# A change to a kernel

A Trainium2 kernel in Tile. Each change is traced through the code before it is run; then its result is given, and at the end why.

## The inputs

From the reference program:

~~~python
D_MODEL = 1024
BATCH = 1
SEQ = 512
DEPTH = 1
MEM_LEN = 256
HG_HEADS = 4
HG_DK = 128
HG_DV = 128
HG_WIDTH = HG_HEADS * HG_DV
HG_CHUNK = 64
SG_GROUPS = 4
SG_DIM = 128
SG_WIDTH = SG_GROUPS * SG_DIM
SG_CHUNK = 128
MIX_WIDTH = HG_WIDTH + SG_WIDTH
IN_WIDTH = 4 * HG_WIDTH + 2 * SG_WIDTH
X_HEADS = 4
X_HEAD_DIM = D_MODEL // X_HEADS
D_FF = 2816
ALPHA = (2.0 * DEPTH) ** 0.25
BETA = (8.0 * DEPTH) ** -0.25
LN_EPS = 1e-5
GRID_W = 64
CTX_LEN = 256
D_BRANCH = D_MODEL // 2
NA_HEAD_DIM = 64
NA_HEADS = D_BRANCH // NA_HEAD_DIM
WIN_ROWS = 8
WIN_COLS = 16
Q_COLS = 16
BAND_COLS = min(Q_COLS + WIN_COLS, GRID_W)
SHORT_CONV_W = 3
CONF_CONV_W = 31
N_BRANCH = 3
EPS = 1e-6
NEG_INF = -1e30
A_Q = 0 * D_BRANCH
A_K = 1 * D_BRANCH
A_V = 2 * D_BRANCH
A_Z = 3 * D_BRANCH
B_B = 4 * D_BRANCH
B_C = 5 * D_BRANCH
B_V = 6 * D_BRANCH
B_Z = 7 * D_BRANCH
C_GLU = 8 * D_BRANCH
C_Z = 10 * D_BRANCH
GATES = 11 * D_BRANCH
D_IN = GATES + N_BRANCH * D_MODEL
_drawn_inputs = setup_inputs
def setup_inputs(seed=0):
    out = dict(first_inputs(seed))
    for name, value in second_inputs(seed + 1).items():
        if name != "x":
            out[name + "_2"] = value
    return out
def setup_inputs(seed=0):
    import zlib
    import numpy as np
    out = dict(_drawn_inputs(seed))
    spreads = {}
    factors = {'ln1_b': 3.6,
     'hg_norm_g': 3.753,
     'sg_ln_g': 5.224,
     'sg_ln_b': 8.0,
     'sg_b_s': 3.923,
     'ln2_b': 4.285,
     'mem_ln_g': 8.0,
     'mem_ln_b': 8.0,
     'ln3_b': 4.113,
     'ln4_b': 4.294,
     'ctx_2': 3.162,
     'q_norm_g_2': 8.0,
     'k_norm_g_2': 8.0,
     'rpb_2': 41.192,
     'conv_conf_b_2': 8.0,
     'ln_conf_g_2': 6.695,
     'ln_conf_b_2': 26.2}
    for name, (base, spread) in spreads.items():
        noise = np.random.default_rng([zlib.crc32(name.encode()), seed]).standard_normal(out[name].shape)
        drawn = base * np.exp(spread * noise) if base else spread * noise
        out[name] = __import__('jax').numpy.asarray(drawn.astype(out[name].dtype))
    for name, factor in factors.items():
        out[name] = (out[name] * factor).astype(out[name].dtype)
    return out
~~~

## The kernel

This version passes the check below. Parts that the changes do not touch are left out, as marked.

~~~python
from contextlib import ExitStack
import numpy as np
import concourse.bass as bass
import concourse.tile as tile
from concourse import mybir
F32 = mybir.dt.float32
F32R = mybir.dt.float32r
I32 = mybir.dt.int32
U8 = mybir.dt.uint8
AF = mybir.ActivationFunctionType
ALU = mybir.AluOpType
AX = mybir.AxisListType
PSUM = bass.MemoryType.PSUM
P = 128
T = 512
NT = 4
D = 1024
KD = 8
FF = 2816
KF = 22
ALPHA = 2.0 ** 0.25
LN_EPS = 1e-5
EPS2 = 1e-6
NEG = -1e30
COLS = [
    ("lb0", 4), ("lb1", 4), ("hgn", 1), ("qn", 1), ("kn", 1), ("cs", 12), ("cw", 124),
    ("cb", 4), ("lcg", 4), ("lcb", 4), ("ng", 8), ("c", 16), ("ba", 24),
]
COL = {}
# ... lines 30 to 33 left out
NCOL = _o
def weight_order():
    o = [("wgu1", f, i) for f in range(1, KF) for i in range(2)]
    half = lambda name, nk: [(name, n, c) for n in range(2) for c in range(nk // 2)]
    four = lambda name: [(name, c) for c in range(4)]
    o += half("wd1", KF) + four("w_v")
    o += [("w_in_f", m) for m in (4, 5, 6, 7, 0, 1, 2, 3)] + four("w_iv") + [("w_in_f", m) for m in range(8, 16)]
    o += [("xa_k", m) for m in range(KD)] + half("w_out", KD)
    o += [("xa_v", n, c) for n in range(2) for c in range(4)] + [("xa_q", m) for m in range(KD)] + half("xa_o", KD)
    o += [("wgu2", f, i) for f in range(KF) for i in range(2)] + half("wd2", KF)
    o += four("w2_k") + four("w2_v")
    o += [("w2_glu", m) for m in range(8)] + [("w2_b", m) for m in range(16)]
    def gates(b):
        r = []
        for j in range(KD):
            r.append(("w2_gate" + b, j))
            if j % 2 == 0:
                r.append(("w2_out" + b, j // 2))
        return r
    o += gates("b") + [("w2_cz", m) for m in range(4)] + four("w2_v") + four("w2_k") + four("w2_q")
    o += [("w2_az", m) for m in range(4)] + gates("c")
    o += [("w2_gatea", 0)]
    for j in range(KD):
        o += [("w2_gatea", j + 1)] if j + 1 < KD else []
        o += [("w2_outa", j // 2)] if j % 2 == 0 else []
    return o + half("w_o", KD)
def program(tc, io, tap=None, stage=99):
    nc = tc.nc
    V, S, G, TE, SY = nc.vector, nc.scalar, nc.gpsimd, nc.tensor, nc.sync
    with ExitStack() as es:
        pool = lambda name, bufs, **kw: es.enter_context(tc.tile_pool(name=name, bufs=bufs, **kw))
        cst = pool("cst", 1)
        wr = pool("wr", 4)
        ws = pool("ws", 4)
        a8 = pool("a8", 18)
        tp = pool("tp", 5)
        sm = pool("sm", 4)
        pa = pool("pa", 4, space=PSUM)
        pb = pool("pb", 4, space=PSUM)
        cnt = [0]
        def nm(s):
            cnt[0] += 1
            return f"{s}{cnt[0]}"
        def slot(dt=F32, shape=(P, 4, T)):
            return a8.tile(list(shape), dt, tag="a8", name=nm("a"))
        def tmp(w=T, dt=F32):
            return tp.tile([P, w], dt, tag="t", name=nm("t"))
        def small(w, tag="s"):
            return sm.tile([P, w], F32, tag=f"{tag}{w}", name=nm("s"))
        def bankA():
            return pa.tile([P, T], F32, tag="A", name=nm("pA"))
        def bankB():
            return pb.tile([P, T], F32, tag="B", name=nm("pB"))
        f32 = lambda ap: ap.bitcast(F32)
        blk = lambda ap, i: ap[:, i * P:(i + 1) * P]
        quad = lambda ap: ap.rearrange("p (j t) -> p j t", j=4)
        active = []
        def spawn(gen):
            if next(gen, active) is not active:
                active.append(gen)
        def tick():
            for g in list(active):
                if next(g, active) is active:
                    active.remove(g)
        def drain():
            while active:
                tick()
        def split(src, hi, lo):
            S.copy(out=hi, in_=src)
            V.tensor_sub(out=lo, in0=src, in1=f32(hi))
        def chunk(src):
            raw = wr.tile([P, 1024], F32, tag="wr", name=nm("wr"))
            SY.dma_start(out=raw, in_=src)
            hi = ws.tile([P, 1024], F32R, tag="wh", name=nm("wh"))
            lo = ws.tile([P, 1024], F32R, tag="wl", name=nm("wl"))
            split(raw, hi, lo)
            return hi, lo
        order = weight_order()
        ready = []
        used = [0]
        AHEAD = 1
        def use(name, *idx):
            i = used[0]
            assert order[i] == (name, *idx), (order[i], name, idx)
            used[0] += 1
            while len(ready) < min(len(order), i + 1 + AHEAD):
                n, *ix = order[len(ready)]
                ready.append(chunk(io[n][tuple(ix)]))
            w = ready[i]
            ready[i] = None
            return w
        def mm3(ps, lh, ll, rh, rl, first, last):
            TE.matmul(ps, lh, rh, start=first, stop=False)
            TE.matmul(ps, lh, rl, start=False, stop=False)
            TE.matmul(ps, ll, rh, start=False, stop=last)
        class Pair:
            def __init__(self, n, w=T):
                self.n = n
                self.per = 4 * T // w
                m = -(-n // self.per)
                self.h = [slot(F32R, (P, self.per, w)) for _ in range(m)]
                self.l = [slot(F32R, (P, self.per, w)) for _ in range(m)]
            def hi(self, k):
                return self.h[k // self.per][:, k % self.per]
            def lo(self, k):
                return self.l[k // self.per][:, k % self.per]
        class Order:
            def __init__(self, x, order):
                self.x, self.order = x, order
            def hi(self, k):
                return self.x.hi(self.order[k])
            def lo(self, k):
                return self.x.lo(self.order[k])
        def feat(ps, w, x, n=KD, w0=0):
            h, l = w
            for k in range(n):
                c = slice(w0 + k * P, w0 + (k + 1) * P)
                mm3(ps, h[:, c], l[:, c], x.hi(k), x.lo(k), k == 0, k == n - 1)
                if k % 4 == 3:
                    tick()
        def feat_halves(pss, wcs, x):
            for i in range(2):
                c = slice(i * T // 2, (i + 1) * T // 2)
                if i == 1:
                    drain()
                for ps, (h, l) in zip(pss, wcs):
                    for k in range(KD):
                        mm3(ps[:, c], blk(h, k), blk(l, k), x.hi(k)[:, c], x.lo(k)[:, c], k == 0, k == KD - 1)
                    tick()
        def tok(ps, w, j, x, k, t, first, last):
            h, l = w
            c = slice(j * T, (j + 1) * T)
            s = slice(t * P, (t + 1) * P)
            mm3(ps, x.hi(k)[:, s], x.lo(k)[:, s], h[:, c], l[:, c], first, last)
        def tok_proj(name, idx, x, evac, nt=NT, bank=bankA):
            wcs = [use(name, *idx, c) for c in range(4)]
            for t in range(nt):
                ps = bank()
                for k in range(KD):
                    tok(ps, wcs[k // 2], k % 2, x, k, t, k == 0, k == KD - 1)
                    if k % 4 == 3:
                        if k == KD - 1:
                            evac(t, ps)
                        tick()
        def keep(dst):
            return lambda t, ps: S.copy(out=dst[:, t], in_=ps)
        def rstd(var, eps, n=1, scale=1.0):
            w, y, t = small(n), small(n), small(n)
            V.tensor_scalar(out=w, in0=var, scalar1=float(0.5 * scale), scalar2=float(0.5 * eps), op0=ALU.mult, op1=ALU.add)
            V.tensor_scalar(out=y.bitcast(I32), in0=w.bitcast(I32), scalar1=1, scalar2=None, op0=ALU.logical_shift_right)
            V.tensor_scalar(out=y.bitcast(I32), in0=y.bitcast(I32), scalar1=-1.0, scalar2=float(1597463007 - (1 << 22) - (1 << 31)), op0=ALU.mult, op1=ALU.add)
            for _ in range(3):
                if n == 1:
                    V.scalar_tensor_tensor(out=t, in0=y, scalar=w, in1=y, op0=ALU.mult, op1=ALU.mult)
                else:
                    V.tensor_mul(out=t, in0=y, in1=y)
                    V.tensor_mul(out=t, in0=t, in1=w)
                V.scalar_tensor_tensor(out=y, in0=t, scalar=1.5, in1=y, op0=ALU.subtract, op1=ALU.mult)
            return y
        def mean_var(parts):
            st = sm.tile([P, len(parts), 6], F32, tag=f"st{len(parts)}", name=nm("st"))
            for i, p in enumerate(parts):
                V.bn_stats(out=st[:, i], in_=p)
            mv = small(2, "mv")
            V.bn_aggr(out=mv, in_=st)
            return mv
        col = cst.tile([P, NCOL], F32, name="col")
        cc = lambda n, i=0, w=1: col[:, COL[n][0] + i:COL[n][0] + i + w]
        ident = cst.tile([P, P], F32, name="ident")
        masks = cst.tile([P, 6, P], U8, name="masks")
        ones = cst.tile([P, P], F32, name="ones")
        neg = cst.tile([P, 3, 32], F32, name="neg")
        lbt = cst.tile([P, 5, 4], F32, name="lbt")
        cs = cst.tile([P, 16], F32, name="cs")
        adaT = cst.tile([P, 24, 2], F32, name="adaT")
        modA = cst.tile([P, 2, KD], F32, name="modA")
        cwh = cst.tile([P, COL["cw"][1]], F32, name="cwh")
        def rows(*names):
            r = slot(F32, (P, 2, D))
            for i, n in enumerate(names):
                G.dma_start(out=r[:, i], in_=io[n].partition_broadcast(P))
            return r
        r01, r23 = slot(F32, (P, 2, D)), slot(F32, (P, 2, D))
        R = [r01[:, 0], r01[:, 1], r23[:, 0], r23[:, 1]]
        stats = {}
        def half_stats(t, n, r):
            if n == 0:
                stats[t] = sm.tile([P, 2, 6], F32, tag="stR", name=nm("st"))
            V.bn_stats(out=stats[t][:, n], in_=r)
        def normalise(r, st, eps, gb):
            mv = small(2, "mv")
            V.bn_aggr(out=mv, in_=st)
            rs = rstd(mv[:, 1:2], eps)
            V.scalar_tensor_tensor(out=r, in0=r, scalar=mv[:, 0:1], in1=gb[:, 0], op0=ALU.subtract, op1=ALU.mult)
            V.scalar_tensor_tensor(out=r, in0=r, scalar=rs, in1=gb[:, 1], op0=ALU.mult, op1=ALU.add)
        def to_feat(xs, x, t, scale=None, bias=None, bank=bankA):
            s = slice(t * P, (t + 1) * P)
            for half in range(2):
                ps = bank()
                for j in range(4):
                    TE.transpose(blk(ps, j), blk(xs, half * 4 + j), ident)
                if x.per == 4:
                    oh, ol = x.h[half][:, :, s], x.l[half][:, :, s]
                else:
                    oh, ol = x.h[0][:, half * 4:half * 4 + 4, s], x.l[0][:, half * 4:half * 4 + 4, s]
                if scale is None:
                    split(quad(ps), oh, ol)
                else:
                    raw = tmp()
                    for j in range(4):
                        k = half * 4 + j
                        S.activation(out=blk(raw, j), in_=blk(ps, j), func=AF.Identity, scale=scale(k), bias=bias(k))
                    split(quad(raw), oh, ol)
        def residual_norm(name, eps):
            gb = rows(name + "_g", name + "_b")
            box = []
            def finish(t):
                normalise(R[t], stats[t], eps, gb)
                yield
                yield
                if not box:
                    box.append(Pair(KD))
                to_feat(R[t], box[0], t)
            return box, finish
        def add_to(scale):
            def evac(t, n, ps):
                r = R[t][:, n * T:(n + 1) * T]
                V.scalar_tensor_tensor(out=r, in0=ps, scalar=scale, in1=r, op0=ALU.mult, op1=ALU.add)
                half_stats(t, n, r)
            return evac
        def down(name, x, nk, evac, finish=None, between=None):
            nch = nk // 2
            last = 3
            for n in range(2):
                bank = bankA if n == 0 else bankB
                pss = [bank() for _ in range(NT)]
                outer = nch if n == 0 else nch - last
                for c in range(outer):
                    wc = use(name, n, c)
                    for t in range(NT):
                        for j in range(2):
                            k = 2 * c + j
                            tok(pss[t], wc, j, x, k, t, k == 0, k == nk - 1)
                        if t % 2:
                            tick()
                if n == 0:
                    for t in range(NT):
                        evac(t, n, pss[t])
                    if between:
                        between()
                else:
                    wcs = [use(name, n, c) for c in range(outer, nch)]
                    for t in range(NT):
                        for i, wc in enumerate(wcs):
                            for j in range(2):
                                k = 2 * (outer + i) + j
                                tok(pss[t], wc, j, x, k, t, k == 0, k == nk - 1)
                        tick()
                        evac(t, n, pss[t])
                        if finish:
                            spawn(finish(t))
        def ffn(i, x, norm, first, inject=None, between=None):
            gs = [(slot(F32R), slot(F32R)) for _ in range(5)]
            gx = slot(F32R)
            class GP:
                def hi(self, k):
                    return gs[k // 4][0][:, k % 4] if k < 20 else gx[:, k - 20]
                def lo(self, k):
                    return gs[k // 4][1][:, k % 4] if k < 20 else gx[:, k - 18]
            g = GP()
            def act(f, pg, pu):
                s = tmp()
                S.activation(out=s, in_=pg, func=AF.Silu)
                V.tensor_mul(out=s, in0=s, in1=pu)
                split(s, g.hi(f), g.lo(f))
            for f in range(first(x, act), KF):
                pg, pu = bankA(), bankA()
                feat(pg, use("wgu" + i, f, 0), x)
                feat(pu, use("wgu" + i, f, 1), x)
                act(f, pg, pu)
                if inject:
                    inject(f)
            box, finish = norm()
            down("wd" + i, g, KF, add_to(0.5 / ALPHA), finish, between)
            return box
        def load_start(x, act):
            xr = [slot(F32), slot(F32)]
            wt = [[], []]
            for half in range(2):
                for i in range(2):
                    raw = wr.tile([P, T], F32, tag="wr", name=nm("w0"))
                    SY.dma_start(out=raw, in_=io["wgu1"][0, i, :, half * T:(half + 1) * T])
                    if half == 0:
                        wt[i] = [ws.tile([P, 1024], F32R, tag=g, name=nm(g)) for g in ("wh", "wl")]
                    c = slice(half * T, (half + 1) * T)
                    split(raw, wt[i][0][:, c], wt[i][1][:, c])
                for k in range(4 * half, 4 * half + 4):
                    raw = xr[half][:, k % 4]
                    SY.dma_start(out=raw, in_=io["xT"][k])
                    split(raw, x.hi(k), x.lo(k))
            pss = [bankA() for _ in range(2)]
            for k in range(KD):
                for ps, (h, l) in zip(pss, wt):
                    mm3(ps, blk(h, k), blk(l, k), x.hi(k), x.lo(k), k == 0, k == KD - 1)
            act(0, *pss)
            return 1
        def halves_start(x, act):
# ... lines 341 to 344 left out
            return 2
        oml, lb = lbt[:, 3], lbt[:, 4]
        def load_rest(f):
            if f == 4:
                for n, dst in (("cols", col), ("ident", ident), ("neg", neg)):
# ... lines 350 to 368 left out
        acc = {}
        def conditioning(n, half):
            w = slot()
            SY.dma_start(out=w.rearrange("p (c j) n -> p c (j n)", c=2), in_=io["w_ada"][n, 2 * half:2 * half + 2].rearrange("c p f -> p c f"))
# ... lines 373 to 396 left out
        def dump():
            drain()
            for t in range(NT):
                SY.dma_start(out=io["out"][t * P:(t + 1) * P], in_=R[t])
        EPS1 = LN_EPS / ALPHA ** 2
        box = ffn("1", Pair(KD), lambda: residual_norm("ln1", EPS1), load_start, load_rest)
        if stage == 1:
            return dump()
        tick()
        x1 = box[0]
# ... lines 407 to 410 left out
        G.dma_start(out=wst, in_=io["sg_wT"])
        tri = tmp(P)
        G.dma_start(out=tri, in_=io["tri"])
        V.tensor_mul(out=wst, in0=wst, in1=tri[:, None, :].to_broadcast([P, 4, P]))
        mraw = slot(F32, (P, 6, P))
        G.dma_start(out=mraw, in_=io["masks"])
        G.tensor_copy(out=masks, in_=mraw)
        vs = slot()
        def sg_norm(t, ps):
            vt = vs[:, t]
            S.activation(out=vt, in_=ps, func=AF.Gelu_apprx_tanh)
# ... lines 422 to 433 left out
        tok_proj("w_v", (), x1, sg_norm)
        FA, KA, QA, VA, GA = (slot() for _ in range(5))
        done = []
        def recur(g):
            two = lambda a: a[:, 2 * g:2 * g + 2].rearrange("p h t -> p (h t)")
            F, K, Q = two(FA), two(KA), two(QA)
            W = 2 * T
# ... lines 441 to 534 left out
            for e in range(2):
# ... lines 536 to 538 left out
                S.activation(out=QA[:, 2 * g + e], in_=pt, func=AF.Identity, scale=cc("hgn"))
        def both():
            yield from recur(0)
            yield from recur(1)
# ... lines 543 to 548 left out
        for h in range(4):
            S.activation(out=FA[:, h], in_=FA[:, h], func=AF.Ln, scale=oml[:, h:h + 1], bias=lb[:, h:h + 1])
        def raw_proj(dst, m0, g):
            ps = bankA()
            feat(ps, use("w_in_f", m0 + g), x1)
            S.copy(out=dst[:, g], in_=ps)
# ... lines 555 to 559 left out
        tok_proj("w_iv", (), x1, keep(VA))
# ... lines 561 to 565 left out
        mx = Pair(KD, 256)
        def memory(t):
            m = wr.tile([P, D], F32, tag="wr", name=nm("mem"))
            G.dma_start(out=m, in_=io["mem"][t * P:(t + 1) * P])
            st = sm.tile([P, 2, 6], F32, tag="stR", name=nm("st"))
            for n in range(2):
                V.bn_stats(out=st[:, n], in_=m[:, n * T:(n + 1) * T])
            normalise(m, st, LN_EPS, mgb)
            yield
            to_feat(m, mx, t, bank=bankB)
        mgb = rows("mem_ln_g", "mem_ln_b")
# ... lines 577 to 603 left out
        box, finish = residual_norm("ln2", EPS1)
        down("w_out", Order(xo, (0, 1, 4, 5, 6, 7, 2, 3)), KD, add_to(1.0 / ALPHA), finish)
        if stage == 2:
            return dump()
        vm = [slot(F32R, (P, 2, D)) for _ in range(2)]
        for n in range(2):
            tok_proj("xa_v", (n,), mx, lambda t, ps: split(ps, vm[0][:, t, n * T:(n + 1) * T], vm[1][:, t, n * T:(n + 1) * T]), nt=2)
        drain()
        x2 = box[0]
        qx = Pair(KD)
        ox = Pair(KD)
        def attend(h):
            ph = slot(F32, (P, 4, 256))
            for u in range(2):
                ps = bankB()
                for t in (2 * u, 2 * u + 1):
                    s = slice(t * P, (t + 1) * P)
                    o = ps[:, (t % 2) * 256:(t % 2 + 1) * 256]
                    for j in range(2):
                        k = 2 * h + j
                        mm3(o, qx.hi(k)[:, s], qx.lo(k)[:, s], kx.hi(k), kx.lo(k), j == 0, j == 1)
                    mxs, sums = small(1), small(1)
                    V.tensor_reduce(out=mxs, in_=o, axis=AX.X, op=ALU.max)
                    V.tensor_scalar(out=mxs, in0=mxs, scalar1=-1.0 / 16.0, scalar2=None, op0=ALU.mult)
                    p = ph[:, t]
                    S.activation(out=p, in_=o, func=AF.Exp, scale=1.0 / 16.0, bias=mxs, accum_out=sums)
                    V.reciprocal(out=sums, in_=sums)
                    V.tensor_scalar(out=p, in0=p, scalar1=sums, scalar2=None, op0=ALU.mult)
                yield
            yield
            pT = Pair(2, T)
            for j in range(2):
                ps = bankB()
                for t in range(NT):
                    TE.transpose(blk(ps, t), ph[:, t, j * P:(j + 1) * P], ident)
                split(ps, pT.hi(j), pT.lo(j))
            yield
            for d in range(2):
                ps = bankB()
                c = slice(h * 256 + d * P, h * 256 + (d + 1) * P)
                for j in range(2):
                    mm3(ps, vm[0][:, j, c], vm[1][:, j, c], pT.hi(j), pT.lo(j), j == 0, j == 1)
                split(ps, ox.hi(2 * h + d), ox.lo(2 * h + d))
        for h in range(4):
            for d in range(2):
                ps = bankA()
                feat(ps, use("xa_q", 2 * h + d), x2)
                split(ps, qx.hi(2 * h + d), qx.lo(2 * h + d))
                if d == 0 and h:
                    spawn(attend(h - 1))
# ... lines 654 to 656 left out
        box, finish = residual_norm("ln3", EPS1)
        down("xa_o", ox, KD, add_to(1.0 / ALPHA), finish)
        if stage == 3:
            return dump()
        x3 = box[0]
        x4d = io["x4"]
        cx = []
        def normed(r, xs, pair, t, which, wait, bank):
            ss = small(2)
            for n in range(2):
                S.activation(out=tmp(), in_=r[:, n * T:(n + 1) * T], func=AF.Square, accum_out=ss[:, n:n + 1])
            s = small(1)
            V.tensor_add(out=s, in0=ss[:, 0:1], in1=ss[:, 1:2])
            rs = rstd(s, EPS2, scale=1.0 / D)
            V.tensor_scalar(out=xs, in0=r, scalar1=rs, scalar2=None, op0=ALU.mult)
            for _ in range(wait):
                yield
            to_feat(xs, pair(), t, lambda k: modA[:, which, k:k + 1], lambda k: adaT[:, k, which:which + 1], bank)
        def one(box, *args):
            def get():
                if not box:
                    box.append(Pair(*args))
                return box[0]
            return get
        def context():
            for t in range(2):
                c = wr.tile([P, D], F32, tag="wr", name=nm("ct"))
                G.dma_start(out=c, in_=io["ctx"][t * P:(t + 1) * P])
                spawn(normed(c, c, one(cx, KD, 256), t, 1, 3, bankA))
        def norm4():
            gb = rows("ln4_g", "ln4_b")
            box = []
            def finish(t):
                normalise(R[t], stats[t], EPS1, gb)
                SY.dma_start(out=x4d[t * P:(t + 1) * P], in_=R[t])
                yield from normed(R[t], R[t], one(box, KD), t, 0, 4, bankB)
            return box, finish
        box = ffn("2", x3, norm4, halves_start, None, context)
        if stage == 4:
            return dump()
        cx = cx[0]
        def head_norm(ps, dst):
            sq = tmp()
            S.activation(out=sq, in_=ps, func=AF.Square)
            ss = small(8)
            V.tensor_reduce(out=ss, in_=sq.rearrange("p (h d) -> p h d", d=64), axis=AX.X, op=ALU.add)
            rs = rstd(ss, EPS2, n=8, scale=1.0 / 64)
            V.tensor_mul(out=dst.rearrange("p (h d) -> p h d", d=64), in0=ps.rearrange("p (h d) -> p h d", d=64),
                         in1=rs[:, :, None].to_broadcast([P, 8, 64]))
        def normed_T(gain, extra, dst, by_column=False):
            def chain(t, ps):
                n = tmp()
                head_norm(ps, n)
                yield
                yield
                pt = bankB()
                for j in range(4):
                    o = blk(pt, j)
                    if by_column:
                        o = o.rearrange("p (c r i) -> p r c i", c=4, r=2)
                    TE.transpose(o, blk(n, j), ident)
                if by_column:
                    o = dst.rearrange("p j (c s) -> p j c s", c=4)[:, :, :, t * 32:(t + 1) * 32]
                    i = pt.rearrange("p (j c s) -> p j c s", j=4, c=4)
                else:
                    o, i = dst[:, :, t * P:(t + 1) * P], quad(pt)
                V.tensor_scalar(out=o, in0=i, scalar1=cc(gain), scalar2=extra, op0=ALU.mult, op1=ALU.mult)
            return lambda t, ps: spawn(chain(t, ps))
        kv = slot(F32, (P, 2, D))
        kc = kv[:, 0].rearrange("p (j t) -> p j t", j=4)
        vc = kv[:, 1].rearrange("p (j t) -> p j t", j=2)
        tok_proj("w2_k", (), cx, normed_T("kn", 1.0, kc), nt=2)
        tok_proj("w2_v", (), cx, keep(vc), nt=2)
        drain()
        x4 = box[0]
        def proj(name, i=0):
            ps = bankA()
            feat(ps, use("w2_" + name, i), x4)
            return ps
# ... lines 736 to 744 left out
                V.tensor_scalar(out=u[:, j], in0=cin[:, j], scalar1=w(15), scalar2=cc("cb", j), op0=ALU.mult, op1=ALU.add)
# ... lines 746 to 775 left out
        M = [slot(), slot()]
# ... lines 777 to 802 left out
        def conf_norm():
            for t in range(NT):
                ps = bankB()
                for j in range(4):
                    TE.transpose(blk(ps, j), u[:, j, t * P:(t + 1) * P], ident)
                mv = mean_var([ps])
                rs = rstd(mv[:, 1:2], EPS2)
                V.tensor_scalar(out=un[:, t], in0=ps, scalar1=mv[:, 0:1], scalar2=rs, op0=ALU.subtract, op1=ALU.mult)
                yield
            yield
            for j in range(4):
                ps = bankB()
                for t in range(NT):
                    TE.transpose(blk(ps, t), un[:, t, j * P:(j + 1) * P], ident)
                s = tmp()
                S.activation(out=s, in_=ps, func=AF.Silu, scale=cc("lcg", j), bias=cc("lcb", j))
                V.tensor_mul(out=s, in0=s, in1=cz[:, j])
                split(s, yc.hi(j), yc.lo(j))
                yield
        spawn(conf_norm())
        vn = slot()
        tok_proj("w2_v", (), x4, keep(vn))
        vb = [slot(), slot()]
        BAND = (0, 8, 24, 32)
        for cb in range(4):
            dst = vb[cb // 2]
            for i in range(4):
                p0 = (i % 2) * 64 + BAND[cb]
                o = (cb % 2) * 2
                G.dma_start(out=dst[i * 32:(i + 1) * 32, o:o + 2], in_=vn[p0:p0 + 32, i // 2:4:2])
        def load_bias(pr):
            b = slot(F32, (P, 3, 2, 256))
            for r in range(8):
                G.dma_start(out=b[r * 16:(r + 1) * 16].rearrange("p k h s -> p (k h) s"), in_=io["rpb"][pr, :, :, (7 - r) * 32:(15 - r) * 32])
            for k in range(3):
                o = b[:, k].rearrange("p h (r j) -> p (h r) j", j=32)
                V.tensor_tensor(out=o, in0=o, in1=neg[:, k, None, :].to_broadcast([P, 16, 32]), op=ALU.add)
            return b
        kT, qT = slot(), slot()
        tok_proj("w2_k", (), x4, normed_T("kn", 1.0, kT))
        tok_proj("w2_q", (), x4, normed_T("qn", 0.125, qT, by_column=True))
# ... lines 844 to 846 left out
        bias, po = {}, {}
        def neighbours(pr, cb):
            kind = 0 if cb == 0 else 2 if cb == 3 else 1
            if cb == 0:
# ... lines 851 to 912 left out
        for half in range(2):
# ... lines 914 to 920 left out
        X = [r01[:, 0], r01[:, 1], r23[:, 0], r23[:, 1]]
# ... lines 922 to 931 left out
def host_arrays(inp):
# ... lines 933 to 947 left out
    fcol = lambda v: np.ascontiguousarray(v.reshape(-1, P).T)
    cols = {
        "lb0": fcol(a["hg_lb_logits"][0]), "lb1": fcol(a["hg_lb_logits"][1]), "hgn": fcol(a["hg_norm_g"]),
        "qn": fcol(np.concatenate([a["q_norm_g_2"][0]] * 2)), "kn": fcol(np.concatenate([a["k_norm_g_2"][0]] * 2)),
        "cs": fcol(a["conv_short_w_2"][0]), "cw": fcol(a["conv_conf_w_2"][0]), "cb": fcol(a["conv_conf_b_2"]),
        "lcg": fcol(a["ln_conf_g_2"]), "lcb": fcol(a["ln_conf_b_2"]), "ng": fcol(a["norm_g_2"]),
        "c": np.concatenate([fcol(a["c_2"]), fcol(a["c_ctx_2"])], axis=1),
# ... lines 955 to 1000 left out
    f["cols"] = np.ascontiguousarray(np.concatenate([cols[n] for n, _ in COLS], axis=1))
    f["ident"] = np.eye(P, dtype=np.float32)
    return f
def kernel(**inputs):
# ... lines 1005 to 1008 left out
    io, arrays = {}, {}
    for name, arr in f.items():
        arr = np.ascontiguousarray(arr)
        arrays[f"in_{name}"] = arr
        io[name] = nc.dram_tensor(f"in_{name}", arr.shape, mybir.dt.from_np(arr.dtype), kind="ExternalInput").ap()
    io["x4"] = nc.dram_tensor("x4", (T, D), F32, kind="Internal").ap()
    io["out"] = nc.dram_tensor("out_0_dram", (T, D), F32, kind="ExternalOutput").ap()
# ... lines 1016 to 1020 left out
~~~

## The check

Each version is built for the chip and then run in the instruction-level simulator with its race detector on. The run must end, and the outputs must be finite and agree with the reference within bounds. A version can fail by a data race, a semaphore race, a deadlock, NaN or inf, wrong values, a read of memory that it has not written, or a refusal by the build. The simulator fills memory that was never written with NaN and refuses most reads of bytes that still belong to an earlier tile. Tile gives a tile its slot at its first write; tiles of one tag take their slots in the order in which the code first writes them, while other ready work may be reordered; a deadlock over slots is found when the kernel is built. The race detector takes semaphore waits and drains, with what follows from them, as order. Queue order serves between TensorE's matmuls and transposes, except in the row-tile case below; on another engine it does not order a compute instruction's write after an earlier compute instruction's read, whatever the distance. It also counts as data races, when nothing orders them, two engines on one PSUM bank and 32-partition quadrant, reads included; two matmuls from different row tiles of one tiling mode into one bank and quadrant; and two Pool instructions in which different Q7 cores both read or both write the same 16 partitions, the cores being counted from each operand's start partition. A wait on an engine's compute instruction covers its earlier compute instructions. Most reads of SBUF or PSUM bytes last written under another tensor's name are refused, padding included.

## Change 1, to the kernel above

~~~diff
--- before.py
+++ after.py
@@ -25,6 +25,7 @@
 COLS = [
     ("lb0", 4), ("lb1", 4), ("hgn", 1), ("qn", 1), ("kn", 1), ("cs", 12), ("cw", 124),
     ("cb", 4), ("lcg", 4), ("lcb", 4), ("ng", 8), ("c", 16), ("ba", 24),
+    ("ln1_g", 8), ("ln1_b", 8), ("ln2_g", 8), ("ln2_b", 8), ("ln3_g", 8), ("ln3_b", 8), ("mem_ln_g", 8), ("mem_ln_b", 8),
 ]
 COL = {}
 _o = 0
@@ -41,7 +42,7 @@
     o += [("xa_k", m) for m in range(KD)] + half("w_out", KD)
     o += [("xa_v", n, c) for n in range(2) for c in range(4)] + [("xa_q", m) for m in range(KD)] + half("xa_o", KD)
     o += [("wgu2", f, i) for f in range(KF) for i in range(2)] + half("wd2", KF)
-    o += four("w2_k") + four("w2_v")
+    o += four("w2_v") + four("w2_k")
     o += [("w2_glu", m) for m in range(8)] + [("w2_b", m) for m in range(16)]
     def gates(b):
         r = []
@@ -50,7 +51,7 @@
             if j % 2 == 0:
                 r.append(("w2_out" + b, j // 2))
         return r
-    o += gates("b") + [("w2_cz", m) for m in range(4)] + four("w2_v") + four("w2_k") + four("w2_q")
+    o += gates("b") + [("w2_cz", m) for m in range(4)] + four("w2_q")
     o += [("w2_az", m) for m in range(4)] + gates("c")
     o += [("w2_gatea", 0)]
     for j in range(KD):
@@ -68,6 +69,7 @@
         a8 = pool("a8", 18)
         tp = pool("tp", 5)
         sm = pool("sm", 4)
+        s1 = pool("s1", 16)
         pa = pool("pa", 4, space=PSUM)
         pb = pool("pb", 4, space=PSUM)
         cnt = [0]
@@ -79,7 +81,7 @@
         def tmp(w=T, dt=F32):
             return tp.tile([P, w], dt, tag="t", name=nm("t"))
         def small(w, tag="s"):
-            return sm.tile([P, w], F32, tag=f"{tag}{w}", name=nm("s"))
+            return (s1 if w == 1 else sm).tile([P, w], F32, tag=f"{tag}{w}", name=nm("s"))
         def bankA():
             return pa.tile([P, T], F32, tag="A", name=nm("pA"))
         def bankB():
@@ -101,11 +103,15 @@
         def split(src, hi, lo):
             S.copy(out=hi, in_=src)
             V.tensor_sub(out=lo, in0=src, in1=f32(hi))
-        def chunk(src):
+        def chunk(src, spare=False):
             raw = wr.tile([P, 1024], F32, tag="wr", name=nm("wr"))
             SY.dma_start(out=raw, in_=src)
-            hi = ws.tile([P, 1024], F32R, tag="wh", name=nm("wh"))
-            lo = ws.tile([P, 1024], F32R, tag="wl", name=nm("wl"))
+            if spare:
+                both = slot(F32R, (P, 2, 1024))
+                hi, lo = both[:, 0], both[:, 1]
+            else:
+                hi = ws.tile([P, 1024], F32R, tag="wh", name=nm("wh"))
+                lo = ws.tile([P, 1024], F32R, tag="wl", name=nm("wl"))
             split(raw, hi, lo)
             return hi, lo
         order = weight_order()
@@ -116,12 +122,14 @@
             i = used[0]
             assert order[i] == (name, *idx), (order[i], name, idx)
             used[0] += 1
-            while len(ready) < min(len(order), i + 1 + AHEAD):
-                n, *ix = order[len(ready)]
-                ready.append(chunk(io[n][tuple(ix)]))
+            load(i + 1 + AHEAD)
             w = ready[i]
             ready[i] = None
             return w
+        def load(upto, spare=False):
+            while len(ready) < min(len(order), upto):
+                n, *ix = order[len(ready)]
+                ready.append(chunk(io[n][tuple(ix)], spare))
         def mm3(ps, lh, ll, rh, rl, first, last):
             TE.matmul(ps, lh, rh, start=first, stop=False)
             TE.matmul(ps, lh, rl, start=False, stop=False)
@@ -151,30 +159,32 @@
                 mm3(ps, h[:, c], l[:, c], x.hi(k), x.lo(k), k == 0, k == n - 1)
                 if k % 4 == 3:
                     tick()
-        def feat_halves(pss, wcs, x):
+        def feat_halves(pss, wcs, normed):
             for i in range(2):
                 c = slice(i * T // 2, (i + 1) * T // 2)
-                if i == 1:
-                    drain()
+                x = normed.need(2 * i, 2 * i + 1)
                 for ps, (h, l) in zip(pss, wcs):
                     for k in range(KD):
                         mm3(ps[:, c], blk(h, k), blk(l, k), x.hi(k)[:, c], x.lo(k)[:, c], k == 0, k == KD - 1)
-                    tick()
+                        if k % 4 == 3:
+                            tick()
         def tok(ps, w, j, x, k, t, first, last):
             h, l = w
             c = slice(j * T, (j + 1) * T)
             s = slice(t * P, (t + 1) * P)
             mm3(ps, x.hi(k)[:, s], x.lo(k)[:, s], h[:, c], l[:, c], first, last)
-        def tok_proj(name, idx, x, evac, nt=NT, bank=bankA):
+        def tok_proj(name, idx, *parts, every=4):
             wcs = [use(name, *idx, c) for c in range(4)]
-            for t in range(nt):
-                ps = bank()
-                for k in range(KD):
-                    tok(ps, wcs[k // 2], k % 2, x, k, t, k == 0, k == KD - 1)
-                    if k % 4 == 3:
+            for x, evac, nt in parts:
+                for t in range(nt):
+                    xt = x.need(t) if isinstance(x, Normed) else x
+                    ps = bankA()
+                    for k in range(KD):
+                        tok(ps, wcs[k // 2], k % 2, xt, k, t, k == 0, k == KD - 1)
                         if k == KD - 1:
                             evac(t, ps)
-                        tick()
+                        if (k + 1) % every == 0:
+                            tick()
         def keep(dst):
             return lambda t, ps: S.copy(out=dst[:, t], in_=ps)
         def rstd(var, eps, n=1, scale=1.0):
@@ -190,6 +200,17 @@
                     V.tensor_mul(out=t, in0=t, in1=w)
                 V.scalar_tensor_tensor(out=y, in0=t, scalar=1.5, in1=y, op0=ALU.subtract, op1=ALU.mult)
             return y
+        def rstd_start(var, eps, scale=1.0):
+            w, r, y = small(1), small(1), small(1)
+            V.tensor_scalar(out=w, in0=var, scalar1=float(-0.5 * scale), scalar2=float(-0.5 * eps), op0=ALU.mult, op1=ALU.add)
+            V.reciprocal(out=r, in_=w)
+            S.activation(out=y, in_=r, func=AF.Sqrt, scale=-0.5)
+            return w, y
+        def rstd_end(w, y):
+            t, z = small(1), small(1)
+            V.scalar_tensor_tensor(out=t, in0=y, scalar=w, in1=y, op0=ALU.mult, op1=ALU.mult)
+            V.scalar_tensor_tensor(out=z, in0=t, scalar=1.5, in1=y, op0=ALU.add, op1=ALU.mult)
+            return z
         def mean_var(parts):
             st = sm.tile([P, len(parts), 6], F32, tag=f"st{len(parts)}", name=nm("st"))
             for i, p in enumerate(parts):
@@ -220,41 +241,53 @@
             if n == 0:
                 stats[t] = sm.tile([P, 2, 6], F32, tag="stR", name=nm("st"))
             V.bn_stats(out=stats[t][:, n], in_=r)
-        def normalise(r, st, eps, gb):
-            mv = small(2, "mv")
-            V.bn_aggr(out=mv, in_=st)
-            rs = rstd(mv[:, 1:2], eps)
-            V.scalar_tensor_tensor(out=r, in0=r, scalar=mv[:, 0:1], in1=gb[:, 0], op0=ALU.subtract, op1=ALU.mult)
-            V.scalar_tensor_tensor(out=r, in0=r, scalar=rs, in1=gb[:, 1], op0=ALU.mult, op1=ALU.add)
-        def to_feat(xs, x, t, scale=None, bias=None, bank=bankA):
+        def to_feat(xs, x, t, scale, bias, bank=bankA):
             s = slice(t * P, (t + 1) * P)
             for half in range(2):
                 ps = bank()
                 for j in range(4):
                     TE.transpose(blk(ps, j), blk(xs, half * 4 + j), ident)
-                if x.per == 4:
-                    oh, ol = x.h[half][:, :, s], x.l[half][:, :, s]
-                else:
-                    oh, ol = x.h[0][:, half * 4:half * 4 + 4, s], x.l[0][:, half * 4:half * 4 + 4, s]
-                if scale is None:
-                    split(quad(ps), oh, ol)
-                else:
-                    raw = tmp()
-                    for j in range(4):
-                        k = half * 4 + j
-                        S.activation(out=blk(raw, j), in_=blk(ps, j), func=AF.Identity, scale=scale(k), bias=bias(k))
-                    split(quad(raw), oh, ol)
+                hs = x.h[half] if x.per == 4 else x.h[0][:, half * 4:half * 4 + 4]
+                ls = x.l[half] if x.per == 4 else x.l[0][:, half * 4:half * 4 + 4]
+                raw = tmp()
+                for j in range(4):
+                    k = half * 4 + j
+                    S.activation(out=blk(raw, j), in_=blk(ps, j), func=AF.Identity, scale=scale(k), bias=bias(k))
+                S.copy(out=hs[:, :, s], in_=quad(raw))
+                yield
+                V.tensor_sub(out=ls[:, :, s], in0=quad(raw), in1=f32(hs[:, :, s]))
+        class Normed:
+            def __init__(self):
+                self.x, self.done = None, set()
+            def pair(self):
+                if self.x is None:
+                    self.x = Pair(KD)
+                return self.x
+            def need(self, *ts):
+                while not self.done.issuperset(ts):
+                    tick()
+                return self.x
         def residual_norm(name, eps):
             gb = rows(name + "_g", name + "_b")
-            box = []
+            out = Normed()
+            g, b = (lambda k: cc(name + "_g", k)), (lambda k: cc(name + "_b", k))
             def finish(t):
-                normalise(R[t], stats[t], eps, gb)
-                yield
-                yield
-                if not box:
-                    box.append(Pair(KD))
-                to_feat(R[t], box[0], t)
-            return box, finish
+                mv = small(2, "mv")
+                V.bn_aggr(out=mv, in_=stats[t])
+                w, y = rstd_start(mv[:, 1:2], eps)
+                yield
+                V.tensor_scalar(out=R[t], in0=R[t], scalar1=mv[:, 0:1], scalar2=rstd_end(w, y), op0=ALU.subtract, op1=ALU.mult)
+                yield
+                yield from to_feat(R[t], out.pair(), t, g, b)
+                out.done.add(t)
+            def affine():
+                for t in range(NT):
+                    tc.keep_in_program_order(V.tensor_mul(out=R[t], in0=R[t], in1=gb[:, 0]))
+                    yield
+                    tc.keep_in_program_order(V.tensor_add(out=R[t], in0=R[t], in1=gb[:, 1]))
+                    yield
+            out.affine = affine
+            return out, finish
         def add_to(scale):
             def evac(t, n, ps):
                 r = R[t][:, n * T:(n + 1) * T]
@@ -283,12 +316,14 @@
                         between()
                 else:
                     wcs = [use(name, n, c) for c in range(outer, nch)]
+                    if finish:
+                        load(used[0] + 4, True)
                     for t in range(NT):
                         for i, wc in enumerate(wcs):
                             for j in range(2):
                                 k = 2 * (outer + i) + j
                                 tok(pss[t], wc, j, x, k, t, k == 0, k == nk - 1)
-                        tick()
+                            tick()
                         evac(t, n, pss[t])
                         if finish:
                             spawn(finish(t))
@@ -307,15 +342,16 @@
                 V.tensor_mul(out=s, in0=s, in1=pu)
                 split(s, g.hi(f), g.lo(f))
             for f in range(first(x, act), KF):
+                x = x.x if isinstance(x, Normed) else x
                 pg, pu = bankA(), bankA()
                 feat(pg, use("wgu" + i, f, 0), x)
                 feat(pu, use("wgu" + i, f, 1), x)
                 act(f, pg, pu)
                 if inject:
                     inject(f)
-            box, finish = norm()
+            normed, finish = norm()
             down("wd" + i, g, KF, add_to(0.5 / ALPHA), finish, between)
-            return box
+            return normed
         def load_start(x, act):
             xr = [slot(F32), slot(F32)]
             wt = [[], []]
@@ -342,6 +378,7 @@
             feat_halves(pss, [use("wgu2", f, i) for f in range(2) for i in range(2)], x)
             for f in range(2):
                 act(f, pss[2 * f], pss[2 * f + 1])
+            spawn(x.affine())
             return 2
         oml, lb = lbt[:, 3], lbt[:, 4]
         def load_rest(f):
@@ -399,11 +436,11 @@
             for t in range(NT):
                 SY.dma_start(out=io["out"][t * P:(t + 1) * P], in_=R[t])
         EPS1 = LN_EPS / ALPHA ** 2
-        box = ffn("1", Pair(KD), lambda: residual_norm("ln1", EPS1), load_start, load_rest)
+        x1 = ffn("1", Pair(KD), lambda: residual_norm("ln1", EPS1), load_start, load_rest)
         if stage == 1:
+            x1.need(0, 1, 2, 3)
+            spawn(x1.affine())
             return dump()
-        tick()
-        x1 = box[0]
         sgw = slot()
         for i, n in enumerate(("sg_ln_g", "sg_ln_b", "sg_b_s")):
             G.dma_start(out=sgw[:, i], in_=io[n].partition_broadcast(P))
@@ -431,7 +468,9 @@
                 V.tensor_scalar(out=c, in0=c, scalar1=mv[:, 2 * g:2 * g + 1], scalar2=rs[:, g:g + 1], op0=ALU.subtract, op1=ALU.mult)
             V.tensor_mul(out=vt, in0=vt, in1=sgw[:, 0])
             V.tensor_add(out=vt, in0=vt, in1=sgw[:, 1])
-        tok_proj("w_v", (), x1, sg_norm)
+        tok_proj("w_v", (), (x1, sg_norm, NT), every=2)
+        spawn(x1.affine())
+        x1 = x1.x
         FA, KA, QA, VA, GA = (slot() for _ in range(5))
         done = []
         def recur(g):
@@ -557,7 +596,7 @@
             raw_proj(QA, 0, h)
             if h == 1:
                 spawn(both())
-        tok_proj("w_iv", (), x1, keep(VA))
+        tok_proj("w_iv", (), (x1, keep(VA), NT))
         done.append("values")
         for g in range(4):
             raw_proj(us, 8, g)
@@ -570,10 +609,11 @@
             st = sm.tile([P, 2, 6], F32, tag="stR", name=nm("st"))
             for n in range(2):
                 V.bn_stats(out=st[:, n], in_=m[:, n * T:(n + 1) * T])
-            normalise(m, st, LN_EPS, mgb)
-            yield
-            to_feat(m, mx, t, bank=bankB)
-        mgb = rows("mem_ln_g", "mem_ln_b")
+            mv = small(2, "mv")
+            V.bn_aggr(out=mv, in_=st)
+            V.tensor_scalar(out=m, in0=m, scalar1=mv[:, 0:1], scalar2=rstd(mv[:, 1:2], LN_EPS), op0=ALU.subtract, op1=ALU.mult)
+            yield
+            yield from to_feat(m, mx, t, lambda k: cc("mem_ln_g", k), lambda k: cc("mem_ln_b", k), bankB)
         for t in range(2):
             spawn(memory(t))
         drain()
@@ -601,15 +641,15 @@
             feat(ps[:, :256], use("xa_k", m), mx)
             split(ps[:, :256], kx.hi(m), kx.lo(m))
         drain()
-        box, finish = residual_norm("ln2", EPS1)
+        x2, finish = residual_norm("ln2", EPS1)
         down("w_out", Order(xo, (0, 1, 4, 5, 6, 7, 2, 3)), KD, add_to(1.0 / ALPHA), finish)
         if stage == 2:
+            x2.need(0, 1, 2, 3)
+            spawn(x2.affine())
             return dump()
         vm = [slot(F32R, (P, 2, D)) for _ in range(2)]
         for n in range(2):
-            tok_proj("xa_v", (n,), mx, lambda t, ps: split(ps, vm[0][:, t, n * T:(n + 1) * T], vm[1][:, t, n * T:(n + 1) * T]), nt=2)
-        drain()
-        x2 = box[0]
+            tok_proj("xa_v", (n,), (mx, lambda t, ps: split(ps, vm[0][:, t, n * T:(n + 1) * T], vm[1][:, t, n * T:(n + 1) * T]), 2), every=2)
         qx = Pair(KD)
         ox = Pair(KD)
         def attend(h):
@@ -644,57 +684,69 @@
                 for j in range(2):
                     mm3(ps, vm[0][:, j, c], vm[1][:, j, c], pT.hi(j), pT.lo(j), j == 0, j == 1)
                 split(ps, ox.hi(2 * h + d), ox.lo(2 * h + d))
-        for h in range(4):
-            for d in range(2):
-                ps = bankA()
-                feat(ps, use("xa_q", 2 * h + d), x2)
-                split(ps, qx.hi(2 * h + d), qx.lo(2 * h + d))
-                if d == 0 and h:
-                    spawn(attend(h - 1))
+        def split_q(m, ps):
+            split(ps, qx.hi(m), qx.lo(m))
+        pss = [bankA() for _ in range(4)]
+        feat_halves(pss, [use("xa_q", m) for m in range(4)], x2)
+        for m in range(4):
+            split_q(m, pss[m])
+        spawn(x2.affine())
+        x2 = x2.x
+        spawn(attend(0))
+        for m in range(4, KD):
+            ps = bankA()
+            feat(ps, use("xa_q", m), x2)
+            split_q(m, ps)
+            if m % 2 == 0:
+                spawn(attend(m // 2 - 1))
         tick()
         spawn(attend(3))
         drain()
-        box, finish = residual_norm("ln3", EPS1)
+        x3, finish = residual_norm("ln3", EPS1)
         down("xa_o", ox, KD, add_to(1.0 / ALPHA), finish)
         if stage == 3:
+            x3.need(0, 1, 2, 3)
+            spawn(x3.affine())
             return dump()
-        x3 = box[0]
         x4d = io["x4"]
-        cx = []
-        def normed(r, xs, pair, t, which, wait, bank):
+        def normed(r, pair, t, which, bank):
             ss = small(2)
             for n in range(2):
                 S.activation(out=tmp(), in_=r[:, n * T:(n + 1) * T], func=AF.Square, accum_out=ss[:, n:n + 1])
+            yield
             s = small(1)
             V.tensor_add(out=s, in0=ss[:, 0:1], in1=ss[:, 1:2])
-            rs = rstd(s, EPS2, scale=1.0 / D)
-            V.tensor_scalar(out=xs, in0=r, scalar1=rs, scalar2=None, op0=ALU.mult)
-            for _ in range(wait):
-                yield
-            to_feat(xs, pair(), t, lambda k: modA[:, which, k:k + 1], lambda k: adaT[:, k, which:which + 1], bank)
-        def one(box, *args):
-            def get():
-                if not box:
-                    box.append(Pair(*args))
-                return box[0]
-            return get
+            w, y = rstd_start(s, EPS2, 1.0 / D)
+            yield
+            V.tensor_scalar(out=r, in0=r, scalar1=rstd_end(w, y), scalar2=None, op0=ALU.mult)
+            yield
+            yield from to_feat(r, pair(), t, lambda k: modA[:, which, k:k + 1], lambda k: adaT[:, k, which:which + 1], bank)
         def context():
+            def chain(t, c):
+                yield from normed(c, lambda: cx, t, 1, bankA)
             for t in range(2):
                 c = wr.tile([P, D], F32, tag="wr", name=nm("ct"))
                 G.dma_start(out=c, in_=io["ctx"][t * P:(t + 1) * P])
-                spawn(normed(c, c, one(cx, KD, 256), t, 1, 3, bankA))
+                spawn(chain(t, c))
         def norm4():
             gb = rows("ln4_g", "ln4_b")
-            box = []
+            out = Normed()
             def finish(t):
-                normalise(R[t], stats[t], EPS1, gb)
-                SY.dma_start(out=x4d[t * P:(t + 1) * P], in_=R[t])
-                yield from normed(R[t], R[t], one(box, KD), t, 0, 4, bankB)
-            return box, finish
-        box = ffn("2", x3, norm4, halves_start, None, context)
+                r = R[t]
+                mv = small(2, "mv")
+                V.bn_aggr(out=mv, in_=stats[t])
+                w, y = rstd_start(mv[:, 1:2], EPS1)
+                V.scalar_tensor_tensor(out=r, in0=r, scalar=mv[:, 0:1], in1=gb[:, 0], op0=ALU.subtract, op1=ALU.mult)
+                yield
+                V.scalar_tensor_tensor(out=r, in0=r, scalar=rstd_end(w, y), in1=gb[:, 1], op0=ALU.mult, op1=ALU.add)
+                SY.dma_start(out=x4d[t * P:(t + 1) * P], in_=r)
+                yield from normed(r, out.pair, t, 0, bankB)
+                out.done.add(t)
+            return out, finish
+        cx = Pair(KD, 256)
+        x4 = ffn("2", x3, norm4, halves_start, None, context)
         if stage == 4:
             return dump()
-        cx = cx[0]
         def head_norm(ps, dst):
             sq = tmp()
             S.activation(out=sq, in_=ps, func=AF.Square)
@@ -725,10 +777,18 @@
         kv = slot(F32, (P, 2, D))
         kc = kv[:, 0].rearrange("p (j t) -> p j t", j=4)
         vc = kv[:, 1].rearrange("p (j t) -> p j t", j=2)
-        tok_proj("w2_k", (), cx, normed_T("kn", 1.0, kc), nt=2)
-        tok_proj("w2_v", (), cx, keep(vc), nt=2)
-        drain()
-        x4 = box[0]
+        vn, kT = slot(), slot()
+        tok_proj("w2_v", (), (cx, keep(vc), 2), (x4, keep(vn), NT), every=2)
+        x4 = x4.x
+        vb = [slot(), slot()]
+        BAND = (0, 8, 24, 32)
+        for cb in range(4):
+            dst = vb[cb // 2]
+            for i in range(4):
+                p0 = (i % 2) * 64 + BAND[cb]
+                o = (cb % 2) * 2
+                G.dma_start(out=dst[i * 32:(i + 1) * 32, o:o + 2], in_=vn[p0:p0 + 32, i // 2:4:2])
+        tok_proj("w2_k", (), (cx, normed_T("kn", 1.0, kc), 2), (x4, normed_T("kn", 1.0, kT), NT))
         def proj(name, i=0):
             ps = bankA()
             feat(ps, use("w2_" + name, i), x4)
@@ -820,16 +880,6 @@
                 split(s, yc.hi(j), yc.lo(j))
                 yield
         spawn(conf_norm())
-        vn = slot()
-        tok_proj("w2_v", (), x4, keep(vn))
-        vb = [slot(), slot()]
-        BAND = (0, 8, 24, 32)
-        for cb in range(4):
-            dst = vb[cb // 2]
-            for i in range(4):
-                p0 = (i % 2) * 64 + BAND[cb]
-                o = (cb % 2) * 2
-                G.dma_start(out=dst[i * 32:(i + 1) * 32, o:o + 2], in_=vn[p0:p0 + 32, i // 2:4:2])
         def load_bias(pr):
             b = slot(F32, (P, 3, 2, 256))
             for r in range(8):
@@ -838,9 +888,8 @@
                 o = b[:, k].rearrange("p h (r j) -> p (h r) j", j=32)
                 V.tensor_tensor(out=o, in0=o, in1=neg[:, k, None, :].to_broadcast([P, 16, 32]), op=ALU.add)
             return b
-        kT, qT = slot(), slot()
-        tok_proj("w2_k", (), x4, normed_T("kn", 1.0, kT))
-        tok_proj("w2_q", (), x4, normed_T("qn", 0.125, qT, by_column=True))
+        qT = slot()
+        tok_proj("w2_q", (), (x4, normed_T("qn", 0.125, qT, by_column=True), NT))
         az = slot()
         ya = Pair(4)
         grid = lambda ap: ap.rearrange("p (r c) -> p r c", c=64)
@@ -998,6 +1047,8 @@
         neg[:, n] = np.where((kcol >= cs) & (kcol < cs + 16), 0.0, NEG)
     f["neg"] = neg
     cols["ba"] = fcol(a["b_ada_2"])
+    for n, _ in COLS[13:]:
+        cols[n] = fcol(a[n])
     f["cols"] = np.ascontiguousarray(np.concatenate([cols[n] for n, _ in COLS], axis=1))
     f["ident"] = np.eye(P, dtype=np.float32)
     return f
~~~

### Trace

1. Hunks in order.
- `COLS` gains eight entries of 8; `weight_order` moves one `w2_v`/`w2_k` pair and drops the later pair.
- Pool `s1` (16 buffers) takes the one-column `small` tiles.
- `chunk(..., spare)` may take an `a8` slot; `load` is factored out of `use`.
- `feat_halves` and `tok_proj` wait through `need`; tick counts change.
- `rstd_start`/`rstd_end` use reciprocal and Sqrt.
- `to_feat` becomes a generator with scale and bias; `Normed` replaces `box`; gain and bias on `R` move to `affine`.
- `down` preloads three spare chunks. The `ffn`, `w_v`, memory and xa_q call sites follow.
- `normed`, `context`, `norm4` are cut into steps; `cx` is made early.
- `vn`, `kT`, `vb` are filled earlier; the host fills the new columns.

2. Does the weight order still match the uses? After `wd2` come `w2_v` and `w2_k`, four each, each used once for `cx` and `x4`; then glu, b, gates b, cz, and `four("w2_q")`. The two later `tok_proj` calls are removed. `assert order[i] == (name, *idx)` agrees with this.

3. Host columns: the old list has 13 entries, so `COLS[13:]` is exactly the new eight. `fcol` of 1024 values gives (128, 8). The old widths sum to 207, so the new total is 271. The `cols` DMA is issued at f == 4 in `load_rest`, before the first `finish`.

4. Is the arithmetic right? `w = -0.5(v+eps)`, `r = -2/(v+eps)`, `y = sqrt(-0.5 r) = (v+eps)^-0.5`. Then `t = y*w*y` is about -0.5 and `z = (t+1.5)*y`, one Newton step. The argument of Sqrt is positive. The Trainium skill's ScalarE page warns that sqrt is loose; the step squares the relative error away. `w` is a [P,1] SBUF scalar, legal on Vector.

5. Is `R` right for the next residual? `finish` leaves the normalised row in `R`, and the transposes read it. `affine` multiplies and adds `gb` later. For x1 it is spawned after `need(3)`, for x2 and x3 after `need(2, 3)`, so all transposes are issued earlier in code. Eight pieces need seven ticks after the spawn; the feats before `w_out`, `xa_o` and `wd2` supply them. Tile orders the write after the transpose reads. Feature side: Identity with `cc(name+"_g", k)` and the bias gives the same affine.

6. Can `need` spin? A finish of `residual_norm` takes a spawn step and four ticks: scalar op, half 0, its subtract with half 1, last subtract and `done.add(t)`. It stays in `active` until then, so the loop ends.

7. Banks in `feat_halves`, a cycle suspected: four result tiles against `to_feat` needing an A bank. For xa_q, two xa_v projections of two tiles at `every=2` give 16 ticks first, so every finish is done. For `wgu2` the bank choice in `halves_start` is left out; take the worse case, A. After `xa_o`, finishes 0 and 1 are done, 2 has had three ticks and 3 none. First writes: ps0; tick 1 ends finish 2; tick 2 gives finish 3 its first bank; ps1; its second bank; ps2 and ps3 wait for those two, which are freed by Identity activations alone. No cycle. In norm4 the B banks wait on `evac(0)`, or on the earlier transpose bank's activations.

8. `a8` slots, 18 in all. wd1, second half: R 2, gb 1, g 11. The spare load follows eight outer chunks (k 0..15), so eight g slots are free: 6 + 3 spares + 4 for x1 = 13. w_out: R 2, xo 4, gb 1, mx 2, kx 2, spares 3, x2 4 = 18, exact. `vm` then waits for xo, whose readers come earlier. FFN2: R 2, gb 1, x3 4, g 11 = 18 once the three spares are consumed in the first halves. Second half of wd2: R 2, gb 1, cx 2, g 3, spares 3, x4 4 = 15.

9. Attention: R 2, gb 1, kx 2, vm 2, x2 4, qx 4, ph of heads 0 and 1 = 17 after m = 4. At the first tick of m = 5, head 0 writes `pT.hi` (18), then `pT.lo` would be the 19th. Who frees it? x2, after the feat of m = 7. That feat needs A banks, freed by `split_q` into qx slots already held, and weights from `wr`/`ws`; none needs a later `a8` tile. Other ready work may run first, so no printed cycle. One condition remains: `affine` is wrapped in `tc.keep_in_program_order`, whose strength the printed code does not show. Were it a barrier for every Vector instruction, the affine piece at the second tick of m = 5 would sit behind the stalled subtract and before the weight subtract for m = 7, and that would close a loop. If it only holds the affine behind earlier work, nothing closes.

10. `ws` has four buffers per tag. Four xa_q chunks are held and the fifth waits for the first, released after the second half; nothing in that half needs the fifth. For `w2_v`, three of the four chunks are spares. `w2_k` holds four, and the glu chunk waits for them.

11. Slots after `w2_v`: R 2, cx 2, x4 4, spares 3, gb 1, kv, vn = 14 before the spares go. Later `kT` and two `vb` live through the convolution, three more than before. At `qT`: x4 4, kv 1, M 2, u, un, cz, yc 2, kT, vb 2, qT = 17. The middle of the convolution is partly left out.

12. Space in bytes: a8 147456, wr 16384, ws 32768, tp 10240 = 206848. Constants: 1088 + 512 + 768 + 512 + 384 + 96 + 64 + 192 + 64 + 512 = 4192, total 211040. `s1` adds 512, giving 211552 of about 212992. Visible `sm` tags (s2, s8, mv2, st1 at 128 each, stR 256) bring it to 212320, leaving about 672. Tags in `sg_norm` and `recur` are hidden; a few at 128 fit. The growth is about 640 bytes. Close, without a printed overflow.

13. Who writes `cx` before `w2_v` reads it? `context` chains start between the halves of wd2; 16 ticks in the eight outer chunks finish both. For x4, `need(t)` waits per tile. `kc` and `kT` chains may still be active at `proj`, but the later ticks and their readers lie far apart in code.

14. Weighing: order, values, banks and printed slot chains close. The riskiest new access is `pT.lo` on a full `a8`, closed by x2's release after the m = 7 feat. Deadlock there through the ordering call, or a space overflow from hidden tags, remains possible. The forecast is a pass.

Verdict before the run: it passes the check (chance of passing: 69 in 100).

### Result

The version passed the check.

## Why change 1 passed

A near version deadlocked:

~~~text
DeadlockException: Deadlock detected!
Tile s1231_8248 (needed by I-8251, InstActivation from kernel.py::200) is waiting for a slot of tag 's1' of pool 'sm' (bufs=4); all of that tag's slots are held by s1225_8238, s1227_8240, s1229_8246, s1230_8247.
Tile wh1348_8813 (needed by I-8815, InstTensorCopy from kernel.py::103) is waiting for a slot of tag 'wh' of pool 'ws' (bufs=4); all of that tag's slots are held by wh1272_8546, wh1339_8795, wh1342_8801, wh1345_8807.
Tile wr1380_9069 (needed by I-9070, InstDMACopy from kernel.py::107) is waiting for a slot of tag 'wr' of pool 'wr' (bufs=4); all of that tag's slots are held by ct1209_8200, ct1213_8207, wr1347_8811, wr1377_9063.
[cut]
~~~

From that version to this one (the hunks that bear on the fault; 4 others are left out):

~~~diff
--- before.py
+++ after.py
@@ -70,4 +70,5 @@
         tp = pool("tp", 5)
         sm = pool("sm", 4)
+        s1 = pool("s1", 16)
         pa = pool("pa", 4, space=PSUM)
         pb = pool("pb", 4, space=PSUM)
@@ -81,5 +82,5 @@
             return tp.tile([P, w], dt, tag="t", name=nm("t"))
         def small(w, tag="s"):
-            return sm.tile([P, w], F32, tag=f"{tag}{w}", name=nm("s"))
+            return (s1 if w == 1 else sm).tile([P, w], F32, tag=f"{tag}{w}", name=nm("s"))
         def bankA():
             return pa.tile([P, T], F32, tag="A", name=nm("pA"))
~~~

The tightest place is the two `context` chains. `normed` takes `s` and calls `rstd_start`, which takes `w, r, y`. It then yields with `w` and `y` still to be read by `rstd_end` at the next tick. One tick runs both chains, so eight `small(1)` tiles are written in the order s, w, r, y, s, w, r, y.

The near version had four slots for tag `s1`. Its message fits that order: s1225 and s1227 are the first chain's `w` and `y`, s1229 and s1230 the second chain's `w` and `r`, and s1231 the second `y`, written by the Sqrt activation. That `r` is read only by this activation. The first `w` and `y` are freed only through `rstd_end`, whose `t` is a later tile of the same tag. The circle closes. The `wr` slots held by ct1209 and ct1213 are those stuck chains; the `wh` wait is likely downstream.

`s1 = pool("s1", 16)`, chosen in `small` for `w == 1`, holds all eight and the next tick's four. The kernel before the change did with four because `rstd` has no yield between taking `w` and its last use. The deciding rule is the message's slot count, with first writes in code order. The build deadlock leaves no program. Sixteen slots alone: not run.

On a chip. No chip run of this version is shown, and a pass in the simulator leaves that open.

The trace in hindsight. No step reached the deciding place: step 13 counts ticks for the `context` chains and step 12 only bytes for `s1`; live `s1` tiles were never counted.

Step 9, "Who frees it? x2, after the feat of m = 7": `ph` of head 0 is released sooner. Its last readers are the j = 1 transposes, which need a B bank, not `pT.lo`. Step 14 repeats this: "closed by x2's release".

Step 11, "qT = 17": the listed terms sum to 16.

The xo count in step 8, the later slots in step 11 and the hidden tags in step 12 rest on left-out lines; step 9 left the strength of the ordering call open, and the loop it feared there would not close either, since `ph` of head 0 frees the slot for `pT.lo`. The pass settles overflow and deadlock for this version.

To carry over. When a change splits a helper across a yield, count, per tag, the tiles that all chains run in one tick keep live, in first-write order, and compare that with the pool's buffers, including the later tile needed to free them.
